# A change to a kernel

A Trainium2 kernel in raw Bass. Each change is traced through the code before it is run; then its result is given, and at the end why.

## The inputs

From the reference program:

~~~python
D_MODEL = 1024
BATCH = 1
SEQ = 256
DEPTH = 1
D_MIX = D_MODEL
RWKV_WIDTH = D_MIX // 2
RWKV_HEAD_DIM = 64
RWKV_HEADS = RWKV_WIDTH // RWKV_HEAD_DIM
DECAY_LORA = 64
ICLR_LORA = 64
GATE_LORA = 128
GLA_V_WIDTH = D_MIX - RWKV_WIDTH
GLA_HEADS = 4
GLA_DV = GLA_V_WIDTH // GLA_HEADS
GLA_DK = GLA_DV // 2
GLA_K_WIDTH = GLA_HEADS * GLA_DK
GLA_GATE_LORA = 16
GLA_TAU = 16.0
GLA_CHUNK = 16
N_GROUPS = 4
EXPERTS_PER_GROUP = 8
N_EXPERTS = N_GROUPS * EXPERTS_PER_GROUP
TOP_K = 2
D_EXPERT = 512
MOE_BLOCK = 128
RMS_EPS = 1e-6
RWKV_GN_EPS = 64e-5
RWKV_SPLITS = (RWKV_WIDTH, RWKV_WIDTH, RWKV_WIDTH, DECAY_LORA, DECAY_LORA, ICLR_LORA, ICLR_LORA, GATE_LORA)
GLA_SPLITS = (GLA_K_WIDTH, GLA_K_WIDTH, GLA_V_WIDTH, GLA_GATE_LORA, GLA_GATE_LORA, GLA_V_WIDTH)
RWKV_COLS = sum(RWKV_SPLITS)
D_IN_PROJ = RWKV_COLS + sum(GLA_SPLITS)
DEPTH_2 = 2
N_EVEN = (DEPTH_2 + 1) // 2
N_ODD = DEPTH_2 // 2
Q_BLOCK = 128
EPS = 1e-6
SB_HEADS = 8
SB_HEAD_DIM = 64
MLA_HEADS = 8
def setup_inputs(seed=0):
    out = dict(first_inputs(seed))
    for name, value in second_inputs(seed + 1).items():
        if name != "x":
            out[name + "_2"] = value
    return out
def setup_inputs(seed=0):
    import zlib
    import numpy as np
    out = dict(_drawn_inputs(seed))
    spreads = {}
    factors = {'rw_ln_b': 4.122,
     'moe_b_coarse': 3.5,
     'moe_b_fine': 3.016,
     'att_q_latent_norm_2': 5.425,
     'att_kv_latent_norm_2': 3.754,
     'att_q_norm_2': 3.385,
     'att_k_norm_2': 4.162,
     'ssm_norm_2': 42.958,
     'ssm_a_re_2': 200.0,
     'dffn_norm_2': 5.68,
     'moe_norm_2': 4.348,
     'ssm_a_im_2': 2.9,
     'ssm_log_dt_2': 2.913,
     'ssm_b_re_2': 2.863,
     'ssm_b_im_2': 3.255,
     'ssm_c_re_2': 2.995,
     'ssm_c_im_2': 2.827}
    for name, (base, spread) in spreads.items():
        noise = np.random.default_rng([zlib.crc32(name.encode()), seed]).standard_normal(out[name].shape)
        drawn = base * np.exp(spread * noise) if base else spread * noise
        out[name] = jnp.asarray(drawn.astype(out[name].dtype))
    for name, factor in factors.items():
        out[name] = (out[name] * factor).astype(out[name].dtype)
    return out
~~~

## The kernel

This version passes the check below. Parts that the changes do not touch are left out, as marked.

~~~python
from contextlib import ExitStack
import numpy as np
import concourse.bass as bass
from concourse import mybir
F32 = mybir.dt.float32
ALU = mybir.AluOpType
ACT = mybir.ActivationFunctionType
AXX = mybir.AxisListType.X
P = 128
T = 256
TT = T // P
D = 1024
KT = D // P
CH = 64
NCH = T // CH
HD = 64
NH = 8
HP = NH // 2
NLEV = 6
STEP = 4
NSTEP = T // STEP
DIRS = 2
W = NH * HD
EXPM = float(np.exp(np.float32(-0.5)))
# ... lines 25 to 34 left out
MR, MN, MQK = 32, 64, 96
# ... lines 36 to 38 left out
NFC = F2 // FC
CAP = P
# ... lines 41 to 43 left out
ROOM = (CAP, THIRDS, THIRDS) + (HALF,) * 5
WIDE = sum(w > HALF for w in ROOM)
# ... lines 46 to 72 left out
    lev = []
# ... lines 74 to 87 left out
    half = MR // 2
    inv = np.float32(10000.0) ** (-np.arange(0, MR, 2, dtype=np.float32) / np.float32(MR))
# ... lines 90 to 102 left out
        self.banks, self.filled, self.emptied = banks, filled, emptied
        self.at, n = {}, 0
        for name, count in stages:
# ... lines 106 to 110 left out
    def claim(self, pe, n):
        if n >= len(self.banks):
            pe.wait_ge(self.emptied, n - len(self.banks) + 1)
        return self.bank(n)
    def take(self, eng, n):
        eng.wait_ge(self.filled, n + 1)
        return self.bank(n)
    def landed(self, eng, n):
        eng.wait_ge(self.emptied, n + 1)
class Own:
    def __init__(self, eng, sem):
        self.eng, self.sem, self.n = eng, sem, 0
# ... lines 123 to 126 left out
    def settle(self):
        if self.n:
            self.eng.wait_ge(self.sem, self.n)
def block_kernel(nc, a, out):
    ctx = ExitStack()
    with ctx:
        def sb(name, shape, dt=F32, stack=None):
            return (stack or ctx).enter_context(nc.sbuf_tensor(name, shape, dt))
        def sem(name):
            return ctx.enter_context(nc.semaphore(name))
# ... lines 137 to 151 left out
        def cst(name, i=0, n=None):
            o, m = C0[name]
            n = m if n is None else n
            return con[:, o + i * n:o + i * n + n]
# ... lines 156 to 159 left out
        ident = cst("ident")
        low = ctx.enter_context(nc.psum_tensor("low", [P, 4, 512], F32))
# ... lines 162 to 165 left out
        Vg = sb("Vg", [P, TT, W], stack=gla)
# ... lines 167 to 178 left out
        gKt = sb("gKt", [P, DIRS, TT, 2 * P], stack=gla)
# ... lines 180 to 185 left out
        rw = ExitStack()
        LN = sb("LN", [P, TT, NH, 2, CH], stack=rw)
        MQ = sb("MQ", [P, TT, NH, 2, CH], stack=rw)
        TAM = sb("TAM", [P, TT, NH, P], stack=rw)
        AR = sb("AR", [P, 4, TT, 2, P], stack=rw)
        BK = sb("BK", [P, 2, 4, T], stack=rw)
        BKh = sb("BKh", [P, 2, 4, T], stack=rw)
        Rf = sb("Rf", [P, TT, 4, P], stack=rw)
        GT = sb("GT", [P, NCH, 4, HD], stack=rw)
        Hc = sb("Hc", [P, NCH, 4, HD], stack=rw)
        S = sb("S", [P, NCH, 4, HD], stack=rw)
        kds = sb("kds", [P, 4, T], stack=rw)
        Vt = sb("Vt", [P, TT, W], stack=rw)
        sca = sb("sca", [P, 3, 4 * T], stack=rw)
        kk = sb("kk", [P, 4, T], stack=rw)
        w2 = sb("w2", [P, W], stack=rw)
        a2 = sb("a2", [P, W], stack=rw)
        pT = sb("pT", [P, 15, T], stack=rw)
# ... lines 204 to 208 left out
        bon = sb("bon", [P, TT, NH], stack=rw)
        headk = sb("headk", [P, 4, 2], stack=rw)
# ... lines 211 to 219 stand in the diff
        BKhd = (BKh, flat2[:, 0:2048].rearrange("p (i k t) -> p i k t", i=2, k=4))
        scad = ([sca[:, i, :] for i in range(3)], [flath[:, 0:1024], flath[:, 1024:2048], flat2[:, 2048:3072]])
        gate_ = pT[:, 4:8, :].rearrange("p a b -> p (a b)").rearrange("p (t w) -> p t w", t=TT)
        gain_ = pT[:, 8:12, :].rearrange("p a b -> p (a b)").rearrange("p (t w) -> p t w", t=TT)
# ... lines 224 to 351 left out
        cum = sem("cum")
        cum_exp = sem("cum_exp")
        rw_ops = sem("rw_ops")
# ... lines 355 to 360 stand in the diff
        wout_filled, wout_emptied = sem("wout_filled"), sem("wout_emptied")
        pool_own = sem("pool_own")
        inv_start = sem("inv_start")
# ... lines 364 to 390 left out
        s5_state = sem("s5_state")
# ... lines 392 to 409 stand in the diff
               ("moe", 3), ("glub", 1), ("route2", 1), ("moec", 1), ("route2b", 1), ("count2", 1), ("rank2", 1)])
        def tile_item(name, t, j=0):
            return V.at[name + "b"] + j if t and name + "b" in V.at else V.at[name] + 2 * t + j
        def piece_item(name, t, j):
# ... lines 414 to 423 stand in the diff
        wout = Ring(psum[4:8], wout_filled, wout_emptied, [("out", 4)])
        sticks = Ring(psum[0:2], stick_filled, stick_emptied, [(f"{n}{p}", 2) for p in range(HP) for n in ("z", "sums")])
        latents = Ring(psum[2:4], latent_filled, latent_emptied, [(f"s{p}", 2) for p in range(HP)])
        class Experts:
# ... lines 428 to 450 left out
            def walk(self, eng, expert):
                expert(0, 0, 2, True, False)
                base = 2 + self.first_len
# ... lines 454 to 733 left out
        def _(pe):
            def mm(o, l, r, start=True, stop=True):
                return nc.tensor.matmul(o, l, r, start=start, stop=stop)
# ... lines 737 to 797 left out
            for d in range(DIRS):
# ... lines 799 to 805 left out
                two = [V.claim(pe, V.at[f"gl{d}_q"] + e) for e in range(2)]
                for t in range(TT):
                    for k in range(2):
                        q, tk = (2 * t + k) * P, slice(t * P, t * P + P)
                        for e in range(2):
                            o = 64 * e
                            last = mm(two[e][:, q:q + P], gK[o:o + 64, d, k, tk], gR[o:o + 64, d, k, tk])
                            if (t, k) == (TT - 1, 1):
                                last.then_inc(V.filled, 1)
# ... lines 815 to 829 stand in the diff
                V.landed(pe, V.at[f"gl{d}_q"] + 1)
                for e in range(2):
                    b = V.claim(pe, V.at[f"gl{d}_own"] + e)
# ... lines 833 to 839 left out
            for d in range(DIRS):
                pe.wait_ge(gl_states, d + 1)
                two = [V.claim(pe, V.at[f"gl{d}_y"] + e) for e in range(2)]
# ... lines 843 to 878 left out
            for j in range(2):
                b = V.claim(pe, V.at["kk"] + j)
                for k in range(2):
                    last = mm(b[:, k * T:k * T + T], cst("headones"), BK[:, 0, 2 * j + k, :])
                last.then_inc(V.filled, 1)
            for i in range(4, 8):
# ... lines 885 to 916 stand in the diff
                    b = S_.claim(pe, S_.at["vt"] + t)
                    for k in range(4):
                        last = nc.tensor.transpose(b[:, k * P:k * P + P], pT[:, 8 + k, t * P:t * P + P], ident)
# ... lines 920 to 991 stand in the diff
                        hc = slice(h * 64, h * 64 + 64)
                        for r in half:
                            mm(b[r, hc], MQ[r, t, h, 1, :], Vt[r, t, hc], True, False)
                            last = mm(b[r, hc], LN[r, t, h, 1, :], TAM[r, t, h, 64:128], False, True)
                    last.then_inc(V.filled, 1)
            def gates():
                pe.wait_ge(gate_in, 16)
                pe.wait_ge(lora_act, 2)
                for t in range(TT):
                    b = S_.claim(pe, S_.at["rw1_gate"] + t)
                    mm(b[:, :], pT[:, 14, t * P:t * P + P], g2[:, :]).then_inc(S_.filled, 1)
# ... lines 1003 to 1010 left out
            def bonus():
# ... lines 1012 to 1023 left out
            def states(d, between):
                order = list(range(NCH))[::1 - 2 * d]
                S_.landed(pe, S_.at[f"rw{d}_h"] + 1)
                V.landed(pe, V.at[f"rw{d}_g"] + 1)
                for i in range(2):
                    c0 = order[i + 1]
                    src = Hc[:, order[0]] if i == 0 else S[:, c0]
# ... lines 1031 to 1033 left out
                    for h in range(NH):
                        o = 64 * (h % 2)
                        last = mm(b[o:o + 64, (h // 2) * 64:(h // 2) * 64 + 64], GT[o:o + 64, c0, h // 2, :],
                                  src[o:o + 64, h // 2, :])
# ... lines 1038 to 1053 stand in the diff
            pe.wait_ge(rw_side, 1)
            local(0, 0)
            values()
            local(0, 1)
# ... lines 1058 to 1063 stand in the diff
            gates()
            other_half()
            bonus()
# ... lines 1067 to 1099 left out
            def expert_hidden(parity, loaded, hid, vn, blocks, at=None):
                vf, ve, vp = hid
                i = 3 * parity if at is None else at
                gate, up = slot[i:i + 2]
# ... lines 1104 to 1763 left out
        def _(act):
            own = Own(act, act_own)
            def f(o, i, func, bias=0.0, scale=1.0, **k):
                return nc.scalar.activation(o, i, func, bias=bias, scale=scale, **k)
# ... lines 1768 to 1770 left out
            def empty(n, *moves):
                b = S_.take(act, n)
                for o, pick, scale in moves:
                    last = f(o, pick(b), ACT.Copy, scale=scale)
                last.then_inc(S_.emptied, 1)
            whole = lambda b: b[:, :]
# ... lines 1777 to 1790 left out
            for d in range(DIRS):
                end = 0 if d else CH - 1
# ... lines 1793 to 1798 left out
                f(gPc[:, d, :], cend, ACT.Exp, scale=1 / 16).then_inc(gl_val, 1)
            for t in range(TT):
                empty(S_.at["gl_v"] + t, (Vg[:, t, :], whole, 1.0))
            for d in range(DIRS):
                b = S_.take(act, S_.at[f"gl{d}_kt"])
                f(gKt[:, d].rearrange("p a b -> p (a b)"), b[:, :], ACT.Copy).then_inc(S_.emptied, 1)
# ... lines 1805 to 1817 left out
            def rates(d):
                for i, name in enumerate(("w0", "a0")):
                    for j in range(2):
                        b = S_.take(act, S_.at[f"rw{d}_lora"] + 2 * i + j)
                        for k in range(2):
                            c = 2 * j + k
# ... lines 1824 to 1842 stand in the diff
            f(pT[:, 12, :], pT[:, 12, :], ACT.Tanh).then_inc(lora_act, 1)
            rw_raw(2)
            rates(0)
# ... lines 1846 to 1852 stand in the diff
            for d in range(DIRS):
                for t in range(TT):
                    n = S_.at[f"rw{d}_tr"] + 3 * t
# ... lines 1856 to 1858 left out
                if d == 0:
                    for t in range(TT):
                        empty(S_.at["vt"] + t, (Vt[:, t, :], whole, 1.0))
# ... lines 1862 to 1868 stand in the diff
                    for j in range(2):
                        empty(S_.at["rw1_mixg"] + j, (hT[:, 4 + 2 * j:6 + 2 * j, :].rearrange("p a b -> p (a b)"),
# ... lines 1871 to 1882 stand in the diff
            for t in range(TT):
# ... lines 1884 to 1897 left out
            def gathered(x):
                def one(i, k, base, first, last):
                    at = {n: j for j, n in enumerate(x.items(first, last))}
                    ph = x.phase(k, first)
                    for c in range(x.nfc):
                        act.wait_ge(x.x_filled, base + at[f"gate{c}"] + 1)
                        if not (first and c == 0):
                            up = at[f"up{c - 1}"] if c else x.back[f"up{x.nfc - 1}"]
                            act.wait_ge(x.x_emptied, base + up + 1)
                        f(sgx[:, :], psum[(ph + at[f"gate{c}"]) % 4][:, :], ACT.Silu).then_inc(x.silu, 1)
                x.walk(act, one)
            def square_piece(t, c):
                cols = slice(c * 512, c * 512 + 512)
                f(xn[:, t, cols], x_sb[:, t, cols], ACT.Square, accum_out=st[:, 2 * t + c:2 * t + c + 1]
                  ).then_inc(piece_squared, 1)
            def scale_tile(name, t):
                act.wait_ge(scaled_by, (0 if name == "ln2" else 2) + t + 1)
                f(xn[:, t, :], x_sb[:, t, :], ACT.Copy, scale=st[:, 84 + t:85 + t]).then_inc(normed, 1)
# ... lines 1916 to 1921 left out
            for t in range(TT):
# ... lines 1923 to 1925 left out
                f(st[:, 18 + t:19 + t], top[:, t, 1:2], ACT.Exp, bias=st[:, 14 + t:15 + t]).then_inc(logit_exp, 1)
            def quads(x):
                m, ring = quads1, quads1.ring
                def hid(e, n, before):
                    b = ring.take(act, ring.at["hid", e])
                    act.sem_inc(gate_read, 1)
                    act.sem_inc(gu_read, 1)
# ... lines 1933 to 1937 left out
                for e in range(N_E1):
# ... lines 1939 to 1945 left out
                    act.sem_inc(down_read, 1)
# ... lines 1947 to 2013 left out
            for u in range(NFC):
# ... lines 2015 to 2021 left out
                if u == 1:
# ... lines 2023 to 2027 left out
                    f(lamF[:, 2, :], lamF[:, 2, :], ACT.Exp).then_inc(s5_val, 1)
# ... lines 2029 to 2057 left out
            for t in range(TT):
                act.wait_ge(logit_max, TT + t + 1)
                f(wexp[:, t, 0:8], lm[:, t, 0:8], ACT.Exp, bias=st[:, 14 + t:15 + t])
                f(st[:, 18 + t:19 + t], top[:, t, 1:2], ACT.Exp, bias=st[:, 14 + t:15 + t]).then_inc(logit_exp, 1)
            def packed(x):
                m, ring = mix2, mix2.ring
                for n, (k, c) in enumerate(m.seq):
# ... lines 2065 to 2068 left out
                    else:
                        src = ring.take(act, ring.at["hid", n])
                    act.sem_inc(gate_read, 1)
                    if n:
                        ring.landed(act, ring.at["hid", n - 1])
                    f(sgx[rows_, :], src[rows_, :], ACT.Silu).then_inc(m.silu, 1)
# ... lines 2075 to 2079 left out
        def _(pool):
            own = Own(pool, pool_own)
            gps = nc.gpsimd
            def mul(o, x, y):
                return gps.tensor_tensor(o, x, y, ALU.mult)
            def do(ins):
                own(ins)
                own.settle()
            def keys(d, o):
                a_ = scad[d][1].rearrange("p (k t) -> p k t", k=4)
# ... lines 2090 to 2094 left out
            by_tile = lambda x: x.rearrange("p k (t c) -> p k t c", t=TT)
            ends = GT[:, :, :, :].rearrange("p g k c -> p (g k) c")
            def end_decays(d):
                gps.tensor_tensor(ends, cst("eye2").unsqueeze(1).to_broadcast([P, 4 * NCH, HD]),
                                  Pc[:, d, :].unsqueeze(2).to_broadcast([P, 4 * NCH, HD]), ALU.mult).then_inc(rw_ends, 1)
# ... lines 2100 to 2102 left out
            pool.sem_inc(rw_kd, 1)
# ... lines 2104 to 2106 left out
            pool.wait_ge(cum_exp, 1)
            mul(BKh[:, 1], BKh[:, 0], kds[:, :, :]).then_inc(rw_kd, 1)
            pool.wait_ge(cum_exp, 3)
            mul(BK[:, 1], BK[:, 0], kds[:, :, :]).then_inc(rw_kd, 1)
            pool.wait_ge(shifted, 5)
            pool.wait_ge(cum_exp, 4)
# ... lines 2113 to 2115 left out
            pool.sem_inc(rw_side, 1)
            pool.wait_ge(rw_summed, 8)
            c, w, a_ = [by_four(x) for x in scad[1]][2], by_four(scad[1][0]), by_four(scad[1][1])
            by_chunk = scad[1][2].rearrange("p (k s) -> p k s", s=CH)
            own(gps.tensor_tensor(BKd[1][:, 1], c, w, ALU.subtract))
            own(gps.tensor_tensor(BKhd[1][:, 1].rearrange("p k (g s) -> p (k g) s", s=CH),
                                  by_chunk[:, :, 0].unsqueeze(2).to_broadcast([P, 4 * NCH, CH]), by_chunk, ALU.subtract))
            own.settle()
# ... lines 2124 to 2143 stand in the diff
            over_tiles = lambda r: r.unsqueeze(1).to_broadcast([P, TT, W])
            heads = lambda x: x.rearrange("p t (h c) -> p t h c", h=NH)
            pool.wait_ge(rows_in, 16)
            S_.landed(pool, S_.at["rw1_gate"] + 1)
            pool.wait_ge(inv_start, 4)
            mul(gain_, gate_, over_tiles(row("ln_w"))).then_inc(rw_folded, 1)
# ... lines 2150 to 2154 left out
            mul(more_, more_, gate_).then_inc(rw_folded, 1)
        @block.vector
        def _(dve):
            own = Own(dve, dve_own)
            vec = nc.vector
            def tt(o, x, y, op):
                return vec.tensor_tensor(o, x, y, op)
# ... lines 2162 to 2166 left out
            def do(ins):
                own(ins)
                own.settle()
            def signal(ins, s, value):
                ins.then_inc(s, 1)
                dve.wait_ge(s, value)
# ... lines 2173 to 2176 left out
            def tiled(x, n):
                return x.unsqueeze(1).to_broadcast([x.shape[0], n, x.shape[1]])
# ... lines 2179 to 2182 left out
            def sum_squares(t, c):
                cols = slice(c * 512, c * 512 + 512)
# ... lines 2185 to 2195 left out
            def scale(name, t):
# ... lines 2197 to 2347 left out
            tt(BK[:, 0], kk[:, :, :], kk[:, :, :], ALU.mult).then_inc(kk_sq, 1)
# ... lines 2349 to 2353 left out
            dve.sem_inc(V.emptied, 2)
            dve.sem_inc(meansq, 1)
# ... lines 2356 to 2370 left out
            dve.sem_inc(cum, 1)
# ... lines 2372 to 2377 left out
            dve.wait_ge(cum_exp, 3)
# ... lines 2379 to 2383 left out
            dve.sem_inc(rw_ops, 1)
            for i in range(5, 8):
# ... lines 2386 to 2430 stand in the diff
                    o = GT[:, c::2].rearrange("p t k c -> p t (k c)")
                    tt(o, b[:, :].rearrange("p (t w) -> p t w", t=TT), o, ALU.add).then_inc(V.emptied, 1)
                for c in range(2):
                    b = V.take(dve, V.at[f"rw{d}_r"] + c)
                    tk = slice(64 * c, 64 * c + 64)
                    tt(Rf[:, :, :, tk], b[:, :].rearrange("p (t k c) -> p t k c", t=TT, k=4),
                       ARd[d][:, :, :, 1, tk].rearrange("p k t c -> p t k c"), ALU.add).then_inc(V.emptied, 1)
# ... lines 2438 to 2445 left out
                for i in range(2):
                    b = V.take(dve, V.at[f"rw{d}_s"] + i)
                    tt(S[:, order[i + 2]].rearrange("p a b -> p (a b)"), b[:, 0:256],
                       Hc[:, order[i + 1]].rearrange("p a b -> p (a b)"), ALU.add).then_inc(V.emptied, 1)
                two = [V.take(dve, V.at[f"rw{d}_y"] + e) for e in range(2)]
# ... lines 2451 to 2472 left out
            def finished(t):
# ... lines 2474 to 2480 left out
                dve.sem_inc(tile_mixed, 1)
# ... lines 2482 to 2487 left out
            dve.sem_inc(mixed, 1)
# ... lines 2489 to 2599 left out
                def take(n):
                    dve.wait_ge(x.x_filled, n + 1)
# ... lines 2602 to 3416 left out
~~~

## The check

Each version is built for the chip and then run in the instruction-level simulator with its race detector on. The run must end, and the outputs must be finite and agree with the reference within bounds. A version can fail by a data race, a semaphore race, a deadlock, NaN or inf, wrong values, a read of memory that it has not written, or a refusal by the build. The simulator fills memory that was never written with NaN and refuses most reads of bytes that still belong to an earlier tile.

## Change 1, to the kernel above

~~~diff
--- before.py
+++ after.py
@@ -211,9 +211,10 @@
         Pc = sb("Pc", [P, DIRS, 4 * NCH], stack=rw)
         Yr = xn[:, :, 0:W]
         flat1 = slot[1][:].rearrange("p a b -> p (a b)")
-        AM = flat1[:, 0:2048].rearrange("p (t h c) -> p t h c", t=TT, h=NH)
+        AM = flat1[:, 0:2048].rearrange("p (t j c) -> p t j c", t=TT, j=NH)
         BKt = flat1[:, 2048:4096].rearrange("p (t i w) -> p t i w", t=TT, i=2)
         X, XT, WM = [sca[:, i, :].rearrange("p (t h c) -> p t h c", t=TT, h=NH) for i in range(3)]
+        by_parity = lambda x: x.rearrange("p (k e) c -> p e k c", e=2)
         flat0, flat2, flath = [x[:].rearrange("p a b -> p (a b)") for x in (slot[0], slot[2], hT)]
         ARd = (AR, flat0[:, 0:2048].rearrange("p (k t i c) -> p k t i c", k=4, t=TT, i=2))
         BKd = (BK, flat0[:, 2048:4096].rearrange("p (i k t) -> p i k t", i=2, k=4))
@@ -355,6 +356,7 @@
         rw_summed = sem("rw_summed")
         rw_kd = sem("rw_kd")
         rw_side = sem("rw_side")
+        rw_turned = sem("rw_turned")
         rw_ends = sem("rw_ends")
         rw_folded = sem("rw_folded")
         tile_mixed = sem("tile_mixed")
@@ -392,18 +394,18 @@
         glu_sig = sem("glu_sig")
         out_ready = sem("out_ready")
         out_done = sem("out_done")
-        inv_at = {}
+        inv_at, inv_len = {}, 0
         for l in range(2, NLEV + 1):
-            for kind in ("w", "x", "xt")[:3] if l < NLEV else ("w", "xt"):
+            for kind, count in (("w", 2), ("mq", 2), ("x", 2)) if l < NLEV else (("w", 2), ("xt", 1)):
                 for t in range(TT):
-                    inv_at[kind, l, t] = len(inv_at)
-            if l < NLEV:
-                inv_at["mq", l] = len(inv_at)
+                    if kind != "mq" or l == t + 2:
+                        inv_at[kind, l, t] = inv_len
+                        inv_len += count
         V = Ring(psum[0:4], v_filled, v_emptied, [
             ("ln1", 4), ("gl_z", 2)]
             + [(f"gl{d}_{n}", 2) for d in range(DIRS) for n in ("q", "h")] + [(f"gl{d}_{n}", 2) for n in ("own", "y") for d in range(DIRS)]
             + [("kk", 2)]
-            + [(f"rw{d}_{n}", c) for d in range(DIRS) for n, c in (("l", 8), ("inv", len(inv_at)), ("g", 2), ("r", 2), ("o", 2), ("s", 2), ("y", 2))]
+            + [(f"rw{d}_{n}", c) for d in range(DIRS) for n, c in (("l", 8), ("inv", inv_len), ("g", 2), ("r", 2), ("o", 2), ("s", 2), ("y", 2))]
             + [("mixT", 2), ("ln2", 3), ("route1", 1), ("ln2c", 1), ("route1b", 1), ("rank1", 1), ("count1", 1),
                ("att", 4), ("lat", 2), ("q_up", 4), ("kv_up", 4), ("wout2", 3),
                ("dffn", 2), ("wout2b", 1), ("dffnb", 2), ("ffn", 4 * NFC), ("ssm", 4), ("u", 4), ("s5y", 4), ("glu", 3),
@@ -414,10 +416,12 @@
             return V.at[name + "c"] if t and j else V.at[name] + 2 * t + j
         def out_item(name, n):
             return V.at[name] + n if n < 3 else V.at[name + "b"]
+        SOLVE_S = (("T2", 2), ("T3", 2), ("T4", 2), ("v0", 2), ("T5", 2), ("v1", 2), ("T6", 2), ("tam", 4), ("h", 2))
         S_ = Ring(psum[4:8], s_filled, s_emptied, [
             ("gl_g", 1), ("gl_qk", 2), ("gl_v", 2), ("gl0_kt", 1), ("gl1_kt", 1), ("gl_og", 2),
-            ("rw_k", 3), ("rw0_lora", 4), ("rw_rest", 5), ("rw0_tr", 6), ("vt", 2), ("rw1_lora", 4), ("rw0_v", 2), ("rw0_tam", 4), ("rw0_h", 2)]
-            + [(f"rw1_{n}", c) for n, c in (("tr", 6), ("gate", 2), ("mixg", 2), ("bonus", 1), ("v", 2), ("tam", 4), ("h", 2))]
+            ("rw_k", 3), ("rw0_lora", 4), ("rw_rest", 5), ("rw0_tr", 6), ("vt", 2), ("rw1_lora", 4)]
+            + [(f"rw0_{n}", c) for n, c in SOLVE_S]
+            + [(f"rw1_{n}", c) for n, c in (("tr", 6), ("gate", 2), ("mixg", 2), ("bonus", 1)) + SOLVE_S]
             + [("lat", 2), ("sqk", 4), ("sv0", 1), ("headsT", 8), ("sv1", 1)]
             + [("pair", 4 * HP)]
             + [("ffn", 7 * (NFC - 1)), ("ffn_last", 4 + 2), ("lag", 4), ("s5in", 16), ("glu", 4)])
@@ -815,15 +819,16 @@
                 if d == 0:
                     S_.landed(pe, S_.at["gl_v"] + 1)
                 S_.landed(pe, S_.at[f"gl{d}_kt"])
-                for c in range(2):
-                    b = V.claim(pe, V.at[f"gl{d}_h"] + c)
-                    for t in range(TT):
-                        for h in range(4):
-                            o = 64 * (h % 2)
-                            last = mm(b[o:o + 64, t * 256 + (h // 2) * P:t * 256 + (h // 2) * P + P],
-                                      gKt[64 * c:64 * c + 64, d, t, h * 64:h * 64 + 64],
-                                      Vg[64 * c:64 * c + 64, t, h * P:h * P + P])
-                    last.then_inc(V.filled, 1)
+                two = [V.claim(pe, V.at[f"gl{d}_h"] + c) for c in range(2)]
+                for t in range(TT):
+                    for k in range(2):
+                        for c in range(2):
+                            for e in range(2):
+                                h, o, q = 2 * k + e, 64 * e, (2 * t + k) * P
+                                last = mm(two[c][o:o + 64, q:q + P], gKt[64 * c:64 * c + 64, d, t, h * 64:h * 64 + 64],
+                                          Vg[64 * c:64 * c + 64, t, h * P:h * P + P])
+                            if (t, k) == (TT - 1, 1):
+                                last.then_inc(V.filled, 1)
             w = arrived(pe, "g3")
             for d in range(DIRS):
                 project(S_.claim(pe, S_.at["gl_og"] + d)[:, :], w, d, 0, 512).then_inc(S_.filled, 1)
@@ -885,32 +890,40 @@
                 rw_project(i)
             half = [slice(64 * c, 64 * c + 64) for c in range(2)]
             def operands(d, t):
-                for j in range(3):
-                    b = S_.claim(pe, S_.at[f"rw{d}_tr"] + 3 * t + j)
+                b = S_.claim(pe, S_.at[f"rw{d}_tr"] + 3 * t)
+                for r in range(2):
                     for k in range(4):
-                        src = ARd[d][:, k, t, 0, :] if j == 0 else BKhd[d][:, j - 1, k, t * P:t * P + P]
-                        last = nc.tensor.transpose(b[:, k * P:k * P + P], src, ident)
+                        for e in half:
+                            j = (4 * r + k) * 64
+                            last = mm(b[e, j:j + 64], ARd[d][e, k, t, 0, half[r]], ident[e, e])
+                last.then_inc(S_.filled, 1)
+                for i in range(2):
+                    b = S_.claim(pe, S_.at[f"rw{d}_tr"] + 3 * t + 1 + i)
+                    for k in range(4):
+                        last = nc.tensor.transpose(b[:, k * P:k * P + P], BKhd[d][:, i, k, t * P:t * P + P], ident)
                     last.then_inc(S_.filled, 1)
-            def products(d, n, t, e, i):
-                b = V.claim(pe, n)
+            def products(d, n, t, i):
+                two = [V.claim(pe, n + e) for e in range(2)]
                 for k in range(4):
-                    for c in range(2):
-                        tk = slice(t * P + 64 * c, t * P + 64 * c + 64)
-                        last = mm(b[half[c], k * P:k * P + P].rearrange("p (a b) -> p a b", a=2),
-                                  BKd[d][half[e], i, k, tk], ARd[d][half[e], k, t, :, half[c]])
-                last.then_inc(V.filled, 1)
+                    for e in range(2):
+                        for c in range(2):
+                            tk = slice(t * P + 64 * c, t * P + 64 * c + 64)
+                            last = mm(two[e][half[c], k * P:k * P + P].rearrange("p (a b) -> p a b", a=2),
+                                      BKd[d][half[e], i, k, tk], ARd[d][half[e], k, t, :, half[c]])
+                        if k == 3:
+                            last.then_inc(V.filled, 1)
             def local(d, t):
                 n = V.at[f"rw{d}_l"] + 4 * t
-                for e in range(2):
-                    b = V.claim(pe, n + e)
-                    for k in range(4):
+                two = [V.claim(pe, n + e) for e in range(2)]
+                for k in range(4):
+                    for e in range(2):
                         for c in range(2):
                             tk = slice(t * P + 64 * c, t * P + 64 * c + 64)
-                            last = mm(b[half[c], k * 64:k * 64 + 64], ARd[d][half[e], k, t, 0, half[c]],
+                            last = mm(two[e][half[c], k * 64:k * 64 + 64], ARd[d][half[e], k, t, 0, half[c]],
                                       BKd[d][half[e], 0, k, tk])
-                    last.then_inc(V.filled, 1)
-                for e in range(2):
-                    products(d, n + 2 + e, t, e, 0)
+                        if k == 3:
+                            last.then_inc(V.filled, 1)
+                products(d, n + 2, t, 0)
             def values():
                 pe.wait_ge(shifted, 7)
                 for t in range(TT):
@@ -920,72 +933,109 @@
                     last.then_inc(S_.filled, 1)
             def solved(d):
                 base = V.at[f"rw{d}_inv"]
-                def by_head(n, t, left, right):
-                    b = V.claim(pe, n)
-                    for h in range(NH):
-                        for r in half:
-                            last = mm(b[r, h * 64:h * 64 + 64], left[r, t, h, :], right[r, t, h, :])
-                    last.then_inc(V.filled, 1)
+                def by_rows(n, t, left, right):
+                    two = [V.claim(pe, n + r) for r in range(2)]
+                    for k in range(4):
+                        for r in range(2):
+                            for e in range(2):
+                                last = mm(two[r][half[e], k * 64:k * 64 + 64], left[half[r], t, 2 * k + e, :],
+                                          right[half[r], t, 2 * k + e, :])
+                            if k == 3:
+                                last.then_inc(V.filled, 1)
+                def by_heads(n, t):
+                    two = [V.claim(pe, n + e) for e in range(2)]
+                    for k in range(4):
+                        for e in range(2):
+                            for r in range(2):
+                                last = mm(two[e][half[r], k * 64:k * 64 + 64], XT[half[e], t, 2 * k + r, :],
+                                          WM[half[e], t, 4 * r + k, :])
+                            if k == 3:
+                                last.then_inc(V.filled, 1)
+                def turned_X(l, t):
+                    b = S_.claim(pe, S_.at[f"rw{d}_T{l}"] + t)
+                    for k in range(4):
+                        last = nc.tensor.transpose(b[:, k * P:k * P + P],
+                                                   X[:, t, 2 * k:2 * k + 2, :].rearrange("p a b -> p (a b)"), ident)
+                    last.then_inc(S_.filled, 1)
+                def own_values(t):
+                    if d == 0:
+                        S_.landed(pe, S_.at["vt"] + t)
+                    V.landed(pe, base + inv_at["mq", t + 2, t] + 1)
+                    two = [S_.claim(pe, S_.at[f"rw{d}_v{t}"] + r) for r in range(2)]
+                    for k in range(4):
+                        for r in range(2):
+                            for e in range(2):
+                                h = 2 * k + e
+                                last = mm(two[r][half[e], k * 64:k * 64 + 64], MQ[half[r], t, h, 0, :],
+                                          Vt[half[r], t, h * 64:h * 64 + 64])
+                            if k == 3:
+                                last.then_inc(S_.filled, 1)
                 LA = LN[:, :, :, 0, :]
                 for l in range(2, NLEV + 1):
                     for t in range(TT):
                         if l == 2:
                             pe.wait_ge(inv_start, 2 * d + t + 1)
                         else:
-                            V.landed(pe, base + inv_at["x", l - 1, t])
-                        by_head(base + inv_at["w", l, t], t, LA, X)
-                    if l < NLEV:
-                        for t in range(TT):
-                            V.landed(pe, base + inv_at["w", l, t])
-                            by_head(base + inv_at["x", l, t], t, XT, WM)
+                            V.landed(pe, base + inv_at["x", l - 1, t] + 1)
+                        by_rows(base + inv_at["w", l, t], t, LA, X)
+                        turned_X(l, t)
+                    if l < 4:
+                        products(d, base + inv_at["mq", l, l - 2], l - 2, 1)
                     for t in range(TT):
-                        V.landed(pe, base + inv_at["w", l, t])
-                        by_head(base + inv_at["xt", l, t], t, WM, XT)
-                    if l < NLEV:
-                        products(d, base + inv_at["mq", l], (l - 2) // 2, (l - 2) % 2, 1)
-                    if l == NLEV - 1:
-                        if d == 0:
-                            S_.landed(pe, S_.at["vt"] + 1)
-                        V.landed(pe, base + inv_at["mq", l])
-                        for t in range(TT):
-                            b = S_.claim(pe, S_.at[f"rw{d}_v"] + t)
-                            for h in range(NH):
-                                for r in half:
-                                    last = mm(b[r, h * 64:h * 64 + 64], MQ[r, t, h, 0, :], Vt[r, t, h * 64:h * 64 + 64])
-                            last.then_inc(S_.filled, 1)
-                S_.landed(pe, S_.at[f"rw{d}_v"] + 1)
+                        S_.landed(pe, S_.at[f"rw{d}_T{l}"] + t)
+                        V.landed(pe, base + inv_at["w", l, t] + 1)
+                        if l < NLEV:
+                            by_heads(base + inv_at["x", l, t], t)
+                        else:
+                            b = V.claim(pe, base + inv_at["xt", l, t])
+                            for j in range(NH):
+                                for e in half:
+                                    last = mm(b[e, j * 64:j * 64 + 64], WM[e, t, 4 * (j % 2) + j // 2, :], XT[e, t, j, :])
+                            last.then_inc(V.filled, 1)
+                    if 4 <= l < NLEV:
+                        own_values(l - 4)
+                S_.landed(pe, S_.at[f"rw{d}_v1"] + 1)
                 for t in range(TT):
                     V.landed(pe, base + inv_at["xt", NLEV, t])
-                    for g in range(2):
-                        b = S_.claim(pe, S_.at[f"rw{d}_tam"] + 2 * t + g)
-                        for q in range(4):
-                            h = 4 * g + q
-                            for r in half:
-                                last = mm(b[r, q * P:q * P + P], XT[r, t, h, :], AM[r, t, h, :])
-                        last.then_inc(S_.filled, 1)
+                    two = [S_.claim(pe, S_.at[f"rw{d}_tam"] + 2 * t + e) for e in range(2)]
+                    for k in range(4):
+                        for e in range(2):
+                            for r in range(2):
+                                last = mm(two[e][half[r], k * P:k * P + P], XT[half[e], t, 2 * k + r, :],
+                                          AM[half[e], t, 4 * r + k, :])
+                            if k == 3:
+                                last.then_inc(S_.filled, 1)
                 S_.landed(pe, S_.at[f"rw{d}_tam"] + 3)
-                for c, r in enumerate(half):
-                    b = V.claim(pe, V.at[f"rw{d}_g"] + c)
-                    for t in range(TT):
-                        for h in range(NH):
-                            q = t * 256 + (h // 2) * 64
-                            last = mm(b[half[h % 2], q:q + 64], TAM[r, t, h, 0:64], BKt[r, t, 0, h * 64:h * 64 + 64])
-                    last.then_inc(V.filled, 1)
-                for c, r in enumerate(half):
-                    b = S_.claim(pe, S_.at[f"rw{d}_h"] + c)
-                    for t in range(TT):
-                        for h in range(NH):
-                            q, hc = t * 256 + (h // 2) * 64, slice(h * 64, h * 64 + 64)
-                            mm(b[half[h % 2], q:q + 64], BKt[r, t, 1, hc], Vt[r, t, hc], True, False)
-                            last = mm(b[half[h % 2], q:q + 64], BKt[r, t, 0, hc], TAM[r, t, h, 64:128], False, True)
-                    last.then_inc(S_.filled, 1)
-                for c, r in enumerate(half):
-                    b = V.claim(pe, V.at[f"rw{d}_r"] + c)
-                    for t in range(TT):
-                        for h in range(NH):
-                            q = t * 256 + (h // 2) * 64
-                            last = mm(b[half[h % 2], q:q + 64], TAM[r, t, h, 0:64], LN[r, t, h, 1, :])
-                    last.then_inc(V.filled, 1)
+                quads = [(c, e) for c in range(2) for e in range(2)]
+                at = lambda t, k: slice(t * 256 + k * 64, t * 256 + k * 64 + 64)
+                two = [V.claim(pe, V.at[f"rw{d}_g"] + c) for c in range(2)]
+                for t in range(TT):
+                    for k in range(4):
+                        for c, e in quads:
+                            r, h = half[c], 2 * k + e
+                            last = mm(two[c][half[e], at(t, k)], TAM[r, t, h, 0:64], BKt[r, t, 0, h * 64:h * 64 + 64])
+                            if (t, k, e) == (TT - 1, 3, 1):
+                                last.then_inc(V.filled, 1)
+                two = [S_.claim(pe, S_.at[f"rw{d}_h"] + c) for c in range(2)]
+                for t in range(TT):
+                    for k in range(4):
+                        for c, e in quads:
+                            r, hc = half[c], slice((2 * k + e) * 64, (2 * k + e) * 64 + 64)
+                            mm(two[c][half[e], at(t, k)], BKt[r, t, 1, hc], Vt[r, t, hc], True, False)
+                        for c, e in quads:
+                            r, h = half[c], 2 * k + e
+                            last = mm(two[c][half[e], at(t, k)], BKt[r, t, 0, h * 64:h * 64 + 64], TAM[r, t, h, 64:128],
+                                      False, True)
+                            if (t, k, e) == (TT - 1, 3, 1):
+                                last.then_inc(S_.filled, 1)
+                two = [V.claim(pe, V.at[f"rw{d}_r"] + c) for c in range(2)]
+                for t in range(TT):
+                    for k in range(4):
+                        for c, e in quads:
+                            r, h = half[c], 2 * k + e
+                            last = mm(two[c][half[e], at(t, k)], TAM[r, t, h, 0:64], LN[r, t, h, 1, :])
+                            if (t, k, e) == (TT - 1, 3, 1):
+                                last.then_inc(V.filled, 1)
                 for t in range(TT):
                     b = V.claim(pe, V.at[f"rw{d}_o"] + t)
                     for h in range(NH):
@@ -1038,16 +1088,17 @@
                     last.then_inc(V.filled, 1)
                     between(i)
                 V.landed(pe, V.at[f"rw{d}_s"] + 1)
-                for e in range(2):
-                    b = V.claim(pe, V.at[f"rw{d}_y"] + e)
-                    o = 64 * e
-                    for g in order[1:]:
-                        t, c = g // 2, g % 2
-                        src = Hc[:, order[0]] if g == order[1] else S[:, g]
-                        for k in range(4):
-                            last = mm(b[64 * c:64 * c + 64, t * 256 + k * 64:t * 256 + k * 64 + 64],
-                                      Rf[o:o + 64, t, k, 64 * c:64 * c + 64], src[o:o + 64, k, :])
-                    last.then_inc(V.filled, 1)
+                two = [V.claim(pe, V.at[f"rw{d}_y"] + e) for e in range(2)]
+                for some in (order[1:2], order[2:]):
+                    for k in range(4):
+                        for e in range(2):
+                            for g in some:
+                                t, c = g // 2, g % 2
+                                src = Hc[:, order[0]] if g == order[1] else S[:, g]
+                                last = mm(two[e][half[c], t * 256 + k * 64:t * 256 + k * 64 + 64],
+                                          Rf[half[e], t, k, half[c]], src[half[e], k, :])
+                            if k == 3 and len(some) > 1:
+                                last.then_inc(V.filled, 1)
             pe.wait_ge(rw_ops, 1)
             for t in range(TT):
                 operands(0, t)
@@ -1058,6 +1109,7 @@
             lora(1)
             solved(0)
             pe.wait_ge(rw_side, 2)
+            pe.wait_ge(rw_turned, 1)
             states(0, lambda i: operands(1, i))
             for t in range(TT):
                 local(1, t)
@@ -1824,19 +1876,19 @@
                             last = f(scad[d][i][:, c * T:c * T + T], b[:, k * T:k * T + T], ACT.Sigmoid,
                                      bias=pcol(name, 4 * d + c))
                         last.then_inc(S_.emptied, 1)
-            def decays(d):
+            def decays(d, which):
                 act.wait_ge(cum, d + 1)
                 end = 0 if d else CH - 1
                 AR, BK, BKh, c = ARd[d], BKd[d], BKhd[d], scad[d][2]
-                f(BKh[:, 0, :, :], BKh[:, 1, :, :], ACT.Exp, scale=-EXPM).then_inc(cum_exp, 1)
-                f(BK[:, 0, :, :], c.rearrange("p (a b) -> p a b", a=4), ACT.Exp, scale=EXPM).then_inc(cum_exp, 1)
-                f(AR[:, :, :, 0, :], BK[:, 1, :, :].rearrange("p k (t c) -> p k t c", t=TT), ACT.Exp,
-                  scale=-EXPM).then_inc(cum_exp, 1)
-                f(AR[:, :, :, 1, :], c.rearrange("p (k t c) -> p k t c", k=4, t=TT), ACT.Exp,
-                  scale=-EXPM).then_inc(cum_exp, 1)
-                f(Pc[:, d, :].rearrange("p (g k) -> p k g", k=4),
-                  c.rearrange("p (k g s) -> p k g s", k=4, s=CH)[:, :, :, end], ACT.Exp,
-                  scale=-EXPM).then_inc(cum_exp, 1)
+                for i in which:
+                    o, x, scale = (
+                        (BKh[:, 0, :, :], BKh[:, 1, :, :], -EXPM),
+                        (BK[:, 0, :, :], c.rearrange("p (a b) -> p a b", a=4), EXPM),
+                        (AR[:, :, :, 0, :], BK[:, 1, :, :].rearrange("p k (t c) -> p k t c", t=TT), -EXPM),
+                        (AR[:, :, :, 1, :], c.rearrange("p (k t c) -> p k t c", k=4, t=TT), -EXPM),
+                        (Pc[:, d, :].rearrange("p (g k) -> p k g", k=4),
+                         c.rearrange("p (k g s) -> p k g s", k=4, s=CH)[:, :, :, end], -EXPM))[i]
+                    f(o, x, ACT.Exp, scale=scale).then_inc(cum_exp, 1)
             rw_raw(0)
             rw_raw(1)
             act.wait_ge(shifted, 1)
@@ -1846,7 +1898,7 @@
             rw_raw(3)
             root("kk", kkn, kkn)
             rw_raw(4)
-            decays(0)
+            decays(0, range(5))
             for i in range(5, 8):
                 rw_raw(i)
             by_head = lambda b: b[:, :].rearrange("p (h c) -> p h c", h=NH)
@@ -1862,7 +1914,6 @@
                     rates(1)
                     act.wait_ge(shifted, 8)
                     f(pT[:, 14, :], pT[:, 14, :], ACT.Sigmoid).then_inc(lora_act, 1)
-                    decays(1)
                 if d:
                     for t in range(TT):
                         empty(S_.at["rw1_gate"] + t, (gate_[:, t, :], whole, 1.0))
@@ -1871,12 +1922,20 @@
                                                       whole, 1.0))
                     empty(S_.at["rw1_bonus"], (bon[:, :, :].rearrange("p a b -> p (a b)"),
                                                lambda b: b[:, 0:TT * NH], 1.0))
+                for l in range(2, NLEV + 1):
+                    for t in range(TT):
+                        empty(S_.at[f"rw{d}_T{l}"] + t, (XT[:, t].rearrange("p j c -> p (j c)"), whole, 1.0))
+                    if d == 0 and l > 3:
+                        decays(1, ((0, 1), (2, 3), (4,))[l - 4])
+                    if 4 <= l < NLEV:
+                        for r in range(2):
+                            empty(S_.at[f"rw{d}_v{l - 4}"] + r,
+                                  (AM[:, l - 4, 4 * r:4 * r + 4, 64:128],
+                                   lambda b: b[:, 0:256].rearrange("p (k c) -> p k c", k=4), 1.0))
                 for t in range(TT):
-                    empty(S_.at[f"rw{d}_v"] + t, (AM[:, t, :, 64:128], by_head, 1.0))
-                for t in range(TT):
-                    for g in range(2):
-                        empty(S_.at[f"rw{d}_tam"] + 2 * t + g,
-                              (TAM[:, t, 4 * g:4 * g + 4, :].rearrange("p a b -> p (a b)"), whole, -1.0))
+                    for e in range(2):
+                        empty(S_.at[f"rw{d}_tam"] + 2 * t + e,
+                              (TAM[:, t, e:NH:2, :], lambda b: b[:, :].rearrange("p (k c) -> p k c", k=4), -1.0))
                 for c in range(2):
                     empty(S_.at[f"rw{d}_h"] + c, (Hc[:, c::2].rearrange("p t k c -> p t (k c)"),
                                                   lambda b: b[:, :].rearrange("p (t w) -> p t w", t=TT), 1.0))
@@ -2124,20 +2183,18 @@
             pool.sem_inc(cum, 1)
             end_decays(0)
             keys(1, w)
-            own(gps.tensor_tensor(kds[:, :, :], kds[:, :, :], w, ALU.add))
             pool.wait_ge(rw_ops, 1)
             do(mul(a_, a_, kk[:, :, :]))
-            pool.wait_ge(cum_exp, 10)
-            own(mul(ARd[1][:, :, :, 0, :], ARd[1][:, :, :, 0, :], by_tile(kk[:, :, :])))
-            own(mul(ARd[1][:, :, :, 1, :], ARd[1][:, :, :, 1, :], by_tile(pT[:, 0:4, :])))
+            pool.wait_ge(cum_exp, 7)
             own(mul(BKd[1][:, 1], BKd[1][:, 0], w))
             own(mul(BKhd[1][:, 1], BKhd[1][:, 0], w))
             own.settle()
             own(mul(BKd[1][:, 0], BKd[1][:, 0], a_))
             own(mul(BKhd[1][:, 0], BKhd[1][:, 0], a_))
-            own(mul(kds[:, :, :], kds[:, :, :], pT[:, 0:4, :]))
             own.settle()
             pool.sem_inc(rw_side, 1)
+            do(gps.tensor_tensor(kds[:, :, :], kds[:, :, :], w, ALU.add))
+            do(mul(kds[:, :, :], kds[:, :, :], pT[:, 0:4, :]))
             pool.sem_inc(rk_ready, 1)
             V.landed(pool, V.at["rw0_s"] + 1)
             end_decays(1)
@@ -2386,45 +2443,51 @@
                 shift(i)
             for d in range(DIRS):
                 order = list(range(NCH))[::1 - 2 * d]
-                lev, levt = (("levb", "levf") if d else ("levf", "levb"))
+                lev = "levb" if d else "levf"
+                def two_banks(n, cols):
+                    V.take(dve, n)
+                    V.take(dve, n + 1)
+                    return low[:, n % 4:n % 4 + 2, 0:cols].rearrange("p e (k c) -> p e k c", k=4)
+                def spread_mask(m, cols):
+                    return m.unsqueeze(1).unsqueeze(1).to_broadcast([P, 2, 4, cols])
                 def masked(n, o):
-                    b = V.take(dve, n)
-                    tt(o.rearrange("p h a b -> p h (a b)"), b[:, :].rearrange("p (h c) -> p h c", h=4),
-                       tiled(cst("maskc", d, P), 4), ALU.mult).then_inc(V.emptied, 1)
+                    tt(by_parity(o.rearrange("p h a b -> p h (a b)")), two_banks(n, 512),
+                       spread_mask(cst("maskc", d, P), P), ALU.mult).then_inc(V.emptied, 2)
                 for t in range(TT):
                     n = V.at[f"rw{d}_l"] + 4 * t
-                    for e in range(2):
-                        b = V.take(dve, n + e)
-                        tt(X[:, t, e:NH:2, :], b[:, 0:256].rearrange("p (h c) -> p h c", h=4),
-                           tiled(cst(lev, 0, CH), 4), ALU.mult).then_inc(V.emptied, 1)
-                    for e in range(2):
-                        masked(n + 2 + e, LN[:, t, e:NH:2])
+                    tt(by_parity(X[:, t]), two_banks(n, 256), spread_mask(cst(lev, 0, CH), CH),
+                       ALU.mult).then_inc(V.emptied, 2)
+                    masked(n + 2, LN[:, t])
                     V.landed(dve, n + 3)
-                    own(tt(XT[:, t], LN[:, t, :, 0, :], tiled(cst(levt, 0, CH), NH), ALU.mult))
-                    own(tt(X[:, t], tiled(cst("eye2"), NH), X[:, t], ALU.subtract))
-                    own.settle()
-                    signal(tt(XT[:, t], tiled(cst("eye2"), NH), XT[:, t], ALU.subtract), inv_start, 2 * d + t + 1)
+                    signal(tt(X[:, t], tiled(cst("eye2"), NH), X[:, t], ALU.subtract), inv_start, 2 * d + t + 1)
                 if d == 0:
                     sums(1)
                 base = V.at[f"rw{d}_inv"]
                 for l in range(2, NLEV + 1):
                     for t in range(TT):
-                        b = V.take(dve, base + inv_at["w", l, t])
-                        tt(WM[:, t], b[:, :].rearrange("p (h c) -> p h c", h=NH), tiled(cst(lev, l - 1, CH), NH),
-                           ALU.mult).then_inc(V.emptied, 1)
-                    for kind, o in (("x", X), ("xt", XT)):
-                        if kind == "x" and l == NLEV:
-                            continue
-                        for t in range(TT):
-                            n = base + inv_at[kind, l, t]
-                            b = V.take(dve, n)
+                        tt(WM[:, t].rearrange("p (r k) c -> p r k c", r=2), two_banks(base + inv_at["w", l, t], 256),
+                           spread_mask(cst(lev, l - 1, CH), CH), ALU.mult).then_inc(V.emptied, 2)
+                    if l < 4:
+                        masked(base + inv_at["mq", l, l - 2], MQ[:, l - 2])
+                    for t in range(TT):
+                        if l < NLEV:
+                            z = two_banks(base + inv_at["x", l, t], 256)
                             if l > 2:
-                                V.landed(dve, base + inv_at[kind, l - 1, t])
-                            tt(o[:, t], o[:, t], b[:, :].rearrange("p (h c) -> p h c", h=NH),
+                                V.landed(dve, base + inv_at["x", l - 1, t] + 1)
+                            tt(by_parity(X[:, t]), by_parity(X[:, t]), z, ALU.subtract).then_inc(V.emptied, 2)
+                        else:
+                            b = V.take(dve, base + inv_at["xt", l, t])
+                            tt(XT[:, t], XT[:, t], b[:, :].rearrange("p (j c) -> p j c", j=NH),
                                ALU.subtract).then_inc(V.emptied, 1)
-                    if l < NLEV:
-                        masked(base + inv_at["mq", l], MQ[:, (l - 2) // 2, (l - 2) % 2:NH:2])
-                own.settle()
+                own.settle()
+                if d == 0:
+                    dve.wait_ge(cum_exp, 10)
+                    own(tt(ARd[1][:, :, :, 0, :], ARd[1][:, :, :, 0, :],
+                           kk[:, :, :].rearrange("p k (t c) -> p k t c", t=TT), ALU.mult))
+                    own(tt(ARd[1][:, :, :, 1, :], ARd[1][:, :, :, 1, :],
+                           pT[:, 0:4, :].rearrange("p k (t c) -> p k t c", t=TT), ALU.mult))
+                    own.settle()
+                    dve.sem_inc(rw_turned, 1)
                 dve.wait_ge(rw_ends, d + 1)
                 for c in range(2):
                     b = V.take(dve, V.at[f"rw{d}_g"] + c)
~~~

### Trace

1. Hunks in order.
 - Setup: AM is renamed to (t j c), `by_parity` is added.
 - New semaphore `rw_turned`.
 - `inv_at` now uses pairs of V items and `inv_len`. S_ gains T2..T6 and v0/v1 items.
 - The gl `h` matmuls are interleaved over two banks.
 - `operands`, `products`, `local` and `solved` are rewritten. XT now comes from PE transposes of X through S_.
 - The `y` stage is interleaved. PE gains a wait on `rw_turned`.
 - ACT: `decays(d, which)` is split. Direction 1 moves into the T loop. ACT writes XT and AM values in new layouts, and TAM as heads e:NH:2.
 - Pool: the wait on `cum_exp` drops from 10 to 7, the AR multiplies leave, and the kds work moves after `rw_side`.
 - DVE: two-bank reads with increments of 2, and AR multiplies after `cum_exp` 10 followed by `rw_turned`.

2. Ring arithmetic. Does `low[:, n % 4:n % 4 + 2, ...]` ever start at bank 3? Before rw0_l: 4+2+8+8+2 = 24. rw0_l takes 24..31, so inv base is 32. For l=2: w at 0 and 2, mq at 4, x at 6 and 8; l=3 begins at 10, l=4 at 20, l=5 at 28, l=6 has w at 36 and 38 and xt at 40 and 41. The total is 42. rw0_g is 74, rw1_l is 84, rw1 inv is 92. Every two-bank item is even, so the slice is banks 0:2 or 2:4. The old length was 32; two directions add 20, which leaves later banks unchanged modulo 4. S_ grows by 12 per direction, also 0 modulo 4. The lines that build `psum` from `low` are left out.

3. Claim order on PE. In `solved`, V order at l=2 is w0, w1, mq, x0, x1. DVE drains w0, w1, mq, x0, x1. At x0, n = base+6 needs emptied base+3, which DVE reaches to base+4 after w1. At l=3, w0 waits for `x, 2, 0` plus 1, and that is emptied base+8. S_ order is T2, T3, T4, v0, T5, v1, T6, tam, h; PE issues and ACT empties the same sequence. No cycle appears.

4. Layout of XT. Transposing X[:, t, 2k:2k+2] puts X of head 2k+e, chunk r, at partitions half e, columns k*128 + r*64. As XT that is j = 2k+r. `by_rows` writes bank r, half e, k, so WM index is 4r+k. `by_heads` multiplies XT[half e, 2k+r] with WM[half e, 4r+k] into bank e, half r, k, and `by_parity(X)` reads that as head 2k+e. The last level uses WM index 4*(j%2)+j//2 = 4r+k. AM from `operands` uses j = 4r+k at half e, and `own_values` writes bank r, half e. `tam` then lands in bank e, half r, and ACT writes TAM heads e:NH:2. All of these agree.

5. Could the interleaved accumulation in the `h` stage lose a partial sum? The four starts go to bank c, half e: four different pairs of bank and half, two quadrants each. Each is closed by its `False, True` matmul before the next start there. The PSUM page (Trainium skill) clears bits per bank and quadrant, so no start touches another open sum.

6. Ordering of the solve buffers. ACT overwrites XT[t] for level l+1 only after T(l+1, t) is filled, which PE issues after `by_heads` of level l. The tensor engine page of the Trainium skill states that matmuls complete in program order, so the reads are over. DVE subtracts from X after the x item, behind the transpose of X. DVE's final XT update follows PE's `S_.landed` on T6, so ACT's write precedes it.

7. New DVE operands: each `tt` has one PSUM input, three free dimensions at most, and a broadcast mask. `then_inc(V.emptied, 2)` is an increment above 1 on a compute instruction. Printed `dve.sem_inc(V.emptied, 2)` is a different form, so it only shows that the count may advance by 2; nothing printed shows the builder refusing it. A small risk remains.

8. The moved decays. Direction 0 makes five increments of `cum_exp`, values 1 to 5. Direction 1 does (0, 1) at l=4, (2, 3) at l=5, (4,) at l=6:
 - i=0 reads BKh[:, 1], writes BKh[:, 0], value 6.
 - i=1 reads c, writes BK[:, 0], value 7.
 - i=2 reads `BK[:, 1, :, :]`, writes AR[..., 0, :], value 8.
 - i=3 reads c, writes AR[..., 1, :], value 9.
 - i=4 reads c, writes Pc, value 10.
 Here BK is BKd[1], flat0[:, 2048:4096].

9. What does Pool need before its products? Pool stored the exclusive cumulative sum earlier: `own(gps.tensor_tensor(BKd[1][:, 1], c, w, ALU.subtract))`. It then runs `pool.wait_ge(cum_exp, 7)` followed by `own(mul(BKd[1][:, 1], BKd[1][:, 0], w))`. That write covers exactly the bytes i=2 reads. Value 7 is i=1's completion; i=2 gives 8. So Pool may start overwriting while ACT has yet to issue i=2.

10. Does another edge close it? Between i=1 and i=2, ACT empties v0 and both T5 items, taking waits on `S_.filled`. Those hold ACT back, not Pool. The only direction 1 wait before i=2 that Pool satisfies is `act.wait_ge(cum, d + 1)`, already met at value 2 before these products. Pool's printed lines between the wait and the multiply contain no wait. ACT does not wait on `rw_side`. PE waits for `rw_side` 2 only after `solved(0)`, later than T5. No path orders read before write or write before read.

11. Cross-check with direction 0: `pool.wait_ge(cum_exp, 3)` precedes `mul(BK[:, 1], BK[:, 0], kds[:, :, :])`. Three is the completion of i=2, the reader of BK[:, 1]. The matching value for direction 1 would be 5+3 = 8, and the old 10 covered it. The BKhd[1][:, 1] write is safe, since its reader is i=0 at 6. BKd[1][:, 0] and BKhd[1][:, 0] have their writers at 7 and 6.

12. What follows in value? If Pool goes first, i=2 takes the exponential of the product exp(c)*w instead of the exclusive sum, and AR of direction 1 is wrong. With the v0 and T5 items between i=1 and i=2, Pool is likely to win. That is a second effect of the same fault.

13. The other moved work. DVE multiplies both AR halves after `cum_exp` 10, settles, and raises `rw_turned`; PE waits for it before `states(0, ...)`, whose `operands(1, i)` is the first reader. The kds pair uses `do`, which settles, before `rk_ready`. DVE's wait for 10 needs T6 only, which PE fills without DVE's later steps, so there is no cycle.

14. Weighing. The layout, ring and accumulation changes hold. The lowered wait leaves Pool's write of BKd[1][:, 1] unordered with ACT's read in i=2 on every schedule. The race detector should report it before output values are compared; wrong values would be the second form. The increment of 2 is a remote build risk. The forecast is a data race.

Verdict before the run: it fails with a data race (chance of passing: 4 in 100).

### Result

The version failed with a data race.

~~~text
RaceCondition: Single-core race (core 0)
READ(slot0) without proper synchronization with prior op WRITE(slot0) which is Pool instruction #24, but this READ is only synchronized with Pool instructions through #16.
Prior Instruction I-11781 :  PL TensorTensor wait:S[cum_exp]>=7 out=[dt.float32@slot0_set+3072:[[4096, 128], [1, 1024]]] in=[dt.float32@slot0_set+2048:[[4096, 128], [1, 1024]], dt.float32@hT_set:[[2048, 128], [1, 1024]]] op=AluOpType.mult  update:S[pool_own]++1
Current Instruction I-10584 : ACT Activation wait:S[cum]>=2 out=[dt.float32@slot0_set:[[4096, 128], [256, 8], [1, 128]]] in=[dt.float32@slot0_set+3072:[[4096, 128], [1, 1024]], 0, -0.6065306663513184, 0] func=ActivationFunctionType.Exp  update:S[cum_exp]++1
~~~

## Trying a fix

Step 9 found it: Pool's TensorTensor, released at `cum_exp` 7, writes slot0 from column 3072, and ACT's Exp, item i=2, reads those bytes before raising `cum_exp` to 8. The repair must hold Pool's write back for that reader; 8 does so without undoing the split.

~~~diff
--- before.py
+++ after.py
@@ -2186,5 +2186,5 @@
             pool.wait_ge(rw_ops, 1)
             do(mul(a_, a_, kk[:, :, :]))
-            pool.wait_ge(cum_exp, 7)
+            pool.wait_ge(cum_exp, 8)
             own(mul(BKd[1][:, 1], BKd[1][:, 0], w))
             own(mul(BKhd[1][:, 1], BKhd[1][:, 0], w))
~~~

At 8 the third direction 1 exponential has completed, so its read of `BKd[1][:, 1]` precedes Pool's write. ACT reaches 8 without any Pool signal raised after this wait, so no cycle forms. Pool's later read of `Pc` in `end_decays(1)` stays ordered through DVE, which waits for 10 before it drains `rw0_s`. The remaining risk is a fault in the new layouts or in left-out lines that the race hid. Chance of passing: 87 in 100.

The patched version passed the check.

The run confirms that at 8 Pool's product into `BKd[1][:, 1]` follows the read; the build and the new layouts pass with it, though the patched version was not run on a chip. It cures the race and keeps the split exponentials. It also orders slightly more than the race needs: the `BKhd[1]` products, whose only exponential is the sixth increment, now wait for the eighth too. The printed lines show no other wait to mend.

## Why change 1 failed

A write into a buffer needs an edge from the buffer's last reader as well as from the writers of its own inputs. The printed counts show that 7 covered the writers but not the reader of `BKd[1][:, 1]`; before the change the wait for 10 took in all five increments of direction 1, the reader's among them. The Trainium skill's architecture page calls unsynchronised access to the same memory a real hazard. A chip could therefore take the exponential of the overwritten product and spoil direction 1; not run.

The trace in hindsight. The forecast was right, and steps 8 to 10 decided it. One sentence of step 7 is false as written: the new multiplies of `ARd[1]` on DVE have two SBUF inputs and no PSUM input or mask, and the subtractions from X and XT take no mask. No new `tt` has more than one PSUM input, so the forecast does not depend on it.

Recounted: inverse length 42 against 32, first base 32, `rw0_g` at 74, second inverse base 92, S_ growth 12 per direction.

The patched version keeps `then_inc(V.emptied, 2)` and the new layouts, so its run settles step 7's build doubt, and the layouts for the simulator only. Step 2 noted that the building of `psum` from `low` is left out. Step 12's claim that Pool likely wins is a guess about timing on a chip; for the simulator, the message names Pool's write as the prior operation.

To carry over. When a group of signalled instructions is split or a wait value is lowered, number each increment again and compare the waited value with the last reader of every buffer that the waiter overwrites, not only with the writers of its inputs, unless another chain of waits already orders that reader before the write.
